# A change to a kernel

A Trainium2 kernel in raw Bass. Each change is traced through the code before it is run; then its result is given, and at the end why.

## The inputs

From the reference program:

~~~python
D_MODEL = 1024
BATCH = 1
SEQ = 256
DEPTH = 2
N_A_LAYERS = DEPTH // 2
N_B_LAYERS = DEPTH - N_A_LAYERS
N_DENSE = (DEPTH + 1) // 2
N_MOE = DEPTH // 2
SSM_WIDTH = D_MODEL
SSM_GROUP = 16
SSM_GROUPS = SSM_WIDTH // SSM_GROUP
SSM_STATE = 64
SSM_CHUNK = 128
DT_MIN = 1e-3
DT_MAX = 1e-1
N_HEADS = 8
QK_NOPE_DIM = 128
QK_ROPE_DIM = 64
V_HEAD_DIM = 128
QK_HEAD_DIM = QK_NOPE_DIM + QK_ROPE_DIM
Q_LORA_RANK = 384
KV_LORA_RANK = 256
ROPE_THETA = 10000.0
Q_BLOCK = 128
SOFTMAX_SCALE = QK_HEAD_DIM ** -0.5
D_FF = 2816
N_EXPERTS = 8
TOP_K = 2
EXPERT_FF = 3584
MOE_BLOCK = 128
NORM_EPS = 1e-6
kernel_name = 'hybrid_s5_mla_moe_yoco'
~~~

The reference program's inputs, by name, type and shape:

~~~text
x: float32 [1, 256, 1024]
c: float32 [1, 1024]
positions: int32 [1, 256]
ada_w: float32 [2, 1024, 6144]
ada_b: float32 [2, 6144]
norm_mix_pre: float32 [2, 1024]
norm_mix_post: float32 [2, 1024]
norm_ffn_pre: float32 [2, 1024]
norm_ffn_post: float32 [2, 1024]
ssm_w_in: float32 [1, 1024, 1024]
ssm_log_step: float32 [1, 64]
ssm_a_re: float32 [1, 64, 64]
ssm_a_im: float32 [1, 64, 64]
ssm_b_re: float32 [1, 64, 64, 16]
ssm_b_im: float32 [1, 64, 64, 16]
ssm_c_re: float32 [1, 64, 16, 64]
ssm_c_im: float32 [1, 64, 16, 64]
ssm_d: float32 [1, 1024]
ssm_w_out: float32 [1, 1024, 2048]
kv_ada_w: float32 [1024, 2048]
kv_ada_b: float32 [2048]
kv_norm: float32 [1024]
mla_w_dkv: float32 [1024, 320]
mla_kv_norm: float32 [256]
mla_w_ukv: float32 [256, 2048]
mla_w_dq: float32 [1, 1024, 384]
mla_q_norm: float32 [1, 384]
mla_w_uq: float32 [1, 384, 1536]
mla_w_o: float32 [1, 1024, 1024]
ffn_w_gu: float32 [1, 1024, 5632]
ffn_w_down: float32 [1, 2816, 1024]
moe_router: float32 [1, 1024, 8]
moe_w_gu: float32 [1, 8, 1024, 7168]
moe_w_down: float32 [1, 8, 3584, 1024]
~~~

## The kernel

This version passes the check below. Parts that the changes do not touch are left out, as marked.

~~~python
import concourse.bass as bass
from concourse import mybir
from contextlib import ExitStack
import numpy as np
FP32 = mybir.dt.float32
FP32R = mybir.dt.float32r
I32 = mybir.dt.int32
U32 = mybir.dt.uint32
ALU = mybir.AluOpType
ACT = mybir.ActivationFunctionType
AX = mybir.AxisListType
P = 128
D = 1024
T = 256
TB = T // P
KD = D // P
BANK = 512
# ... lines 18 to 22 left out
PAIRS_KT = PAIRS // KD
CHUNK = 128
WORK = 14000
HEADS, NOPE, ROPE, VD = 8, 128, 64, 128
# ... lines 27 to 32 stand in the diff
E_GROUPS = EFF // FG
SLOTS_E = P
ITEMS = EXPERTS + 3
E_TILES = E_GROUPS + E_GROUPS // 2
QUARTER = WCOLS // 4
Q_OUT = 0
Q_FFN = 4 * 4
Q_EXP = Q_FFN + 4 * 16 + 2
E_QUARTERS = 4 * E_TILES
SPLIT0 = WORK - 8 * QUARTER
C_ID, C_MASK, C_TRI, C_ONES, C_IOTA, C_FREQ = 0, 128, 256, 384, 512, 640
C_STEP = 672
C_N = 800
V_MIXPRE, V_MIXPOST, V_FFNPRE, V_FFNPOST = 0, 16, 32, 48
V_KVNORM, V_KVLORA, V_QNORM, V_SSMD, V_ADAB, V_C = 64, 72, 74, 77, 85, 197
# ... lines 48 to 79 left out
    tiles = [("ada", i, WCOLS) for i in range(4)]
# ... lines 81 to 90 left out
    tiles += [("wo", i, WCOLS) for i in range(2)]
    return tiles
def build(nc, a, out):
    ctx = ExitStack()
    sems = {}
    def S(name):
        if name not in sems:
            sems[name] = ctx.enter_context(nc.semaphore(name))
        return sems[name]
    at_byte = {}
    def sb(name, cols, dt=FP32, rows=P):
        at_byte[name] = -(-nc.sbuf_base // 32) * 32
        return ctx.enter_context(nc.sbuf_tensor(name, [rows, cols], dt))
    TILES = tile_list()
    N0 = len(TILES)
    AT = {(w, i): n for n, (w, i, _) in enumerate(TILES)}
    SUMMED = [AT["ada", t] for t in DVE_ADA]
    def tile_done(n):
        if n in SUMMED:
            return S("ada_summed"), SUMMED.index(n) + 1
        return S("tile_used"), n + 1 - sum(m < n for m in SUMMED)
    with ctx:
        ring = sb("ring", SLOTS * WCOLS)
        cons = sb("cons", C_N)
# ... lines 115 to 130 left out
        idx8 = sb("idx8", TB * 8, U32)
        reg_i = sb("reg_i", 16, I32)
# ... lines 133 to 139 left out
        psum = ctx.enter_context(nc.psum_tensor("psum", [P, 8 * BANK], FP32))
        ident = cons[:, C_ID:C_ID + P]
        ones = cons[:, C_ONES:C_ONES + P]
        iota = cons[:, C_IOTA:C_IOTA + P]
        def bank(b, o=0, n=BANK, p0=0, p1=P):
            return psum[p0:p1, b * BANK + o:b * BANK + o + n]
# ... lines 146 to 148 left out
            def take(self, n):
                self.at += n
                assert self.at <= WORK, self.at
                return work[:, self.at - n:self.at]
# ... lines 153 to 155 left out
        def cols(ap, o, n=1):
            return ap[:, o:o + n]
# ... lines 158 to 171 left out
        sums = [cols(g_im, 0, BANK), cols(g_im, BANK, BANK), tabs[1][0], tabs[1][1], cols(g_im, 0, BANK)]
# ... lines 173 to 186 left out
        krT = m.take(T)
        cqT = m.take(3 * T)
        kT = m.take(HEADS * T)
        vv = m.take(TB * HEADS * VD)
# ... lines 191 to 198 stand in the diff
        m = Area()
        e_sg = m.take(2 * FG)
        e_h = m.take(2 * FG)
        e_hi, e_lo = (rounded(f"e_{n}", "work", m.skip(4 * P), 4 * P) for n in ("hi", "lo"))
        xe_hi, xe_lo = (rounded(f"xe_{n}", "work", m.skip(KD * P), KD * P) for n in ("hi", "lo"))
        pm = m.take(TB * P)
        pT = rounded("pT_e", "work", m.skip(T), T)
# ... lines 206 to 208 left out
        acc = hT
        lg = m.take(TB * 8)
        mx = m.take(TB * 8)
        ixf = m.take(TB * 8)
# ... lines 213 to 219 stand in the diff
        eid = m.take(8)
        silu_tab = m.take(1)
        assert m.at <= SPLIT0
        block = ctx.enter_context(nc.Block())
# ... lines 224 to 227 left out
        NORMS = {"mix0": 0, "mix0p": 4, "ffn0": 8, "ffn0p": 12, "mix1": 16, "kvl": 20, "ql": 24,
                 "mix1p": 28, "ffn1": 32, "ffn1p": 36}
        SQUARED = {"mix0": 1, "ffn0": 2, "ffn0p": 4, "mix1": 5, "kvl": 6, "ql": 7, "mix1p": 9, "ffn1": 10, "ffn1p": 11}
        NORMED = {"mix0": 1, "ffn0": 2, "mix1": 3, "kvl": 5, "ql": 7, "ffn1": 8}
        TURNED = ["mix0", "ffn0", "mix1", "ffn1"]
        MODULATED = ["mix0", "ffn0", "mix1", "kv", "ffn1"]
        RESIDUALS = ["mix0p", "ffn0p", "mix1p", "ffn1p"]
        ACT_SLICES, DVE_SLICES = (0, 1, 4, 5), (2, 3, 6, 7)
        @block.sync
        def _(sp):
            sp.dma_start(vec[:, :], a["vec"]).then_inc(S("vec_loaded"), 16)
            sp.dma_start(cons[:, :], a["cons"]).then_inc(S("cons_loaded"), 16)
            sp.dma_start(x[:, :].rearrange("p (b d) -> p b d", b=TB),
                         a["x"].rearrange("(b p) d -> p b d", p=P)).then_inc(S("x_loaded"), 16)
            for n, (w, i, c) in enumerate(TILES):
                if n >= SLOTS:
                    sp.wait_ge(*tile_done(n - SLOTS))
# ... lines 245 to 249 left out
            def expert_tiles(j, e):
                for t in range(E_TILES):
                    kind, g = tile_order(E_GROUPS)[t]
                    n = N0 + t
                    sp.wait_ge(S("tile_used"), tile_done(n - SLOTS)[1] + E_TILES * j)
                    src = a["e_gu"][e, g, :, :] if kind == "gu" else a["e_dn"][e, g, :, :]
                    sp.dma_start(tile(n), src).then_inc(S(f"tile_loaded{n % SLOTS}"), 16)
            with sp.Fori(0, EXPERTS) as j:
                expert_tiles(j, j)
            sp.wait_ge(S("items_ready"), 1)
            n_items = sp.value_load(reg_i[0:1, 0:1], min_val=EXPERTS, max_val=ITEMS)
# ... lines 261 to 271 left out
        def _(act):
# ... lines 273 to 276 left out
            def squares(tag, src, junk, wait, n, src1=None):
# ... lines 278 to 280 left out
                act.activation(junk, src, ACT.Square, accum_out=cols(stat, k)).then_inc(S("squares"), 1)
# ... lines 282 to 285 left out
            def normed(tag):
                k = NORMS[tag] + 2
                act.wait_ge(S("rstd"), k // 4 + 1)
                act.activation(cols(xn, D, D), cols(x, D, D), ACT.Copy, scale=cols(stat, k + 1)
                               ).then_inc(S("normed_act"), 1)
            def modulate(turned, scale, shift, dst):
                for k in ACT_SLICES:
                    act.wait_ge(S("turned"), 4 * TURNED.index(turned) + k // 2 + 1)
                    act.activation(cols(dst, k * T, T), bank(k // 2, (k % 2) * T, T), ACT.Identity,
                                   scale=cols(mcol, scale + k), bias=cols(adaC, shift + k)
                                   ).then_inc(S("mod_act"), 1)
            def ada_row(i, t):
                act.wait_ge(*tile_done(AT["ada", t]))
                if i >= 1:
                    act.wait_ge(S("ada_turned"), i)
                act.activation(rowbuf[0:1, :], bank(6 + i % 2, 0, BANK, 0, 1), ACT.Copy).then_inc(S("ada_row"), 1)
# ... lines 302 to 308 left out
            act.activation(q[5], q[3], ACT.Sin, scale=0.5).then_inc(S("theta_sin"), 1)
# ... lines 310 to 314 left out
            act.activation(cols(rope, 64, 64), rp[0], ACT.Sin, scale=TWO_PI).then_inc(S("rope_tab"), 1)
            act.activation(cols(rope, 0, 64), rp[1], ACT.Sin, scale=TWO_PI).then_inc(S("rope_tab"), 1)
            def tables(k):
# ... lines 318 to 324 left out
                act.activation(sin, ph_a, ACT.Sin, scale=TWO_PI).then_inc(S("table"), 1)
                act.activation(ph_b, ph_a, ACT.Abs).then_inc(S("phase_abs"), 1)
                act.wait_ge(S("phase_abs"), k + 1)
                act.activation(cos, ph_b, ACT.Sin, scale=-TWO_PI, bias=half_pi).then_inc(S("table"), 1)
            tables(0)
            act.wait_ge(S("blocks_loaded"), 16)
            act.activation(c_im, c_im, ACT.Copy, scale=-1.0).then_inc(S("c_negated"), 1)
            act.wait_ge(*tile_done(AT["w_in", 1]))
            for k in ACT_SLICES:
                act.activation(cols(hT, k * T, T), bank(k // 2, (k % 2) * T, T), ACT.Copy).then_inc(S("u_act"), 1)
            act.wait_ge(S("bb_turned"), 4)
            act.activation(bbT[1], psum[:, 6 * BANK:8 * BANK], ACT.Copy).then_inc(S("bbT_im"), 1)
            act.activation(cn_re, c_re, ACT.Copy, scale=-1.0).then_inc(S("c_negated"), 1)
# ... lines 338 to 354 left out
            def split(q0, n, o, quarters, j=0, first=0):
                for i in range(first, quarters):
                    qn = q0 + i
                    if i == first:
                        act.wait_ge(S(f"tile_loaded{n % SLOTS}"), 16 * (n // SLOTS + 1) + j * 16 * (E_TILES // SLOTS))
                    if qn >= 4:
                        act.wait_ge(S("quarter_used"), qn - 3 + j * E_QUARTERS)
                    act.activation(w_hi[qn % 4][:, :], tile(n, i * QUARTER, QUARTER), ACT.Copy
                                   ).then_inc(S("w_hi"), 1)
            split(Q_OUT, AT["w_out", 0], 0, 4)
            for i in range(4):
                if i < 3:
                    split(Q_OUT + 4 * (i + 1), AT["w_out", i + 1], 0, 4)
# ... lines 368 to 373 left out
                for b in range(TB if i >= 1 else 0):
# ... lines 375 to 377 left out
                    act.activation(cols(f_h, b * FG, FG), cols(zz, b * D + (i - 1) * FG, FG), ACT.Square,
                                   accum_out=cols(z_squares, 4 * b + i - 1)).then_inc(S("z_squares"), 1)
            act.activation(cols(tab_junk, 10), cols(ones, 0), ACT.Sqrt)
            root("mix0p")
            split(Q_FFN, AT["ffn_gu", 0], 0, 4)
            squares("ffn0", cols(x, 0, D), cols(hsT, 0, D), "residual_pool", 1)
            normed("ffn0")
            act.wait_ge(S("gates"), 2)
# ... lines 386 to 393 stand in the diff
                wide = blocks_ * P
                def used(kind, g):
                    return q0 + quarters_before(groups, kind, g) + (4 if kind == "gu" else 2) + j * E_QUARTERS
                def part(kind, g, i0=0, i1=4):
                    q1 = q0 + quarters_before(groups, kind, g)
                    if kind == "gu":
                        split(q1, n0 + place(groups, kind, g), 0, i1, j, i0)
                    else:
                        h = 2 * (g % 2)
                        split(q1 - h, n0 + place(groups, kind, g // 2), 0, h + 2, j, h)
                def silu(g):
                    act.wait_ge(S("quarter_used"), used("gu", g))
                    for b in range(blocks_):
                        if blocks_ == 2:
                            if g >= 1:
                                act.wait_ge(S(tag + "_h"), 2 * g - 1 + b)
                            src, dst = bank(2 * (g % 2) + b, 0, FG), cols(sg, b * FG, FG)
                        else:
                            if g >= 2:
                                act.wait_ge(S(tag + "_h"), g - 1 + j * groups)
                            src, dst = bank(g % 2, 0, FG), cols(sg, (g % 2) * FG, FG)
                        act.activation(dst, src, ACT.Silu).then_inc(S(tag + "_silu"), 1)
                def turned(g):
# ... lines 417 to 419 left out
                    act.activation(h_hi[:, (g % 2) * 2 * wide:(g % 2 + 1) * 2 * wide],
                                   bank(TURN_BANK[blocks_][g % 2], 0, 2 * wide),
                                   ACT.Copy).then_inc(S(tag + "_hi"), 1)
# ... lines 423 to 431 left out
                for g in range(groups):
# ... lines 433 to 442 left out
                    if g + 2 == groups and blocks_ == 1:
                        item_tokens(j + 1)
            swiglu("f", TB, F_GROUPS, f_hi, f_sg, AT["ffn_gu", 0], Q_FFN, 0)
# ... lines 446 to 448 left out
            normed("mix1")
# ... lines 450 to 453 left out
            for k in range(2):
                act.wait_ge(S("ckv_turned"), 1)
                act.activation(cols(ckvT, k * T, T), bank(2, k * T, T), ACT.Copy, scale=cols(vec, V_KVLORA + k)
                               ).then_inc(S("ckvT"), 1)
            squares("ql", cols(cq, 0, QLORA), cols(xn, 0, QLORA), "cq", 1)
            for k in range(3):
                act.wait_ge(S("cq_turned"), 1)
                act.activation(cols(cqT, k * T, T), psum[:, 3 * BANK + k * T:3 * BANK + (k + 1) * T], ACT.Copy,
                               scale=cols(vec, V_QNORM + k)).then_inc(S("cqT"), 1)
            for i in range(8):
                act.wait_ge(S("kq"), i + 1)
                dst = kT if i < 4 else qT
# ... lines 466 to 489 stand in the diff
                    act.activation(cols(xeT, k * P, P), psum[:, 6 * BANK + k * P:6 * BANK + (k + 1) * P],
                                   ACT.Identity, scale=cols(mcol, 32 + k), bias=cols(adaC, 48 + A_SHF + k)
                                   ).then_inc(S("xe_act"), 1)
                act.wait_ge(S("xe_act"), 4 * j + 4)
                act.activation(xe_hi[:, 0:BANK], cols(xeT, 0, BANK), ACT.Copy).then_inc(S("xe_hi"), 1)
                act.wait_ge(S("xe_dve"), 4 * j + 4)
                act.activation(xe_hi[:, BANK:D], cols(xeT, BANK, BANK), ACT.Copy).then_inc(S("xe_hi"), 1)
            def gated_result(j):
                act.wait_ge(S("quarter_used"), Q_EXP + E_QUARTERS * j)
                act.wait_ge(S("gate_s"), j + 1)
# ... lines 500 to 505 stand in the diff
                    swiglu("e", 1, E_GROUPS, e_hi, e_sg, N0, Q_EXP, j)
                with act.Else():
                    act.nop()
            gated_result(n_items)
            squares("ffn1p", cols(acc, 0, D), cols(hsT, 0, D), "experts_done", 1)
        @block.gpsimd
        def _(pool):
            def phases(k):
                if k >= 1:
                    pool.wait_ge(S("table"), 2 * k)
                step_ = cols(cons, C_STEP, CHUNK).unsqueeze(1).broadcast_to([P, PAIRS_KT, CHUNK])
                pool.tensor_tensor(ph_a.rearrange("p (q t) -> p q t", t=CHUNK),
                                   turns[:, PAIRS_KT * k:PAIRS_KT * (k + 1)].unsqueeze(2)
                                   .broadcast_to([P, PAIRS_KT, CHUNK]), step_, ALU.mult
                                   ).then_inc(S("phase_step"), 1)
                pool.wait_ge(S("phase_step"), 2 * k + 1)
                pool.tensor_scalar(ph_b, ph_a, MAGIC, MAGIC, ALU.add, ALU.subtract).then_inc(S("phase_step"), 1)
                pool.wait_ge(S("phase_step"), 2 * k + 2)
                pool.tensor_tensor(ph_a, ph_a, ph_b, ALU.subtract).then_inc(S("phase"), 1)
# ... lines 525 to 539 left out
            for i in range(3):
                pool.wait_ge(S("scaled"), i + 1)
                src = (zz, hsT, hsT)[i]
                pool.tensor_tensor(cols(x, 0, D), cols(x, 0, D), cols(src, 0, D), ALU.add
                                   ).then_inc(S("residual_pool"), 1)
            pool.wait_ge(S("items_ready"), 1)
            n_items = pool.value_load(reg_i[0:1, 0:1], min_val=EXPERTS, max_val=ITEMS)
            def item_tokens(j):
                for c in range(2):
                    pool.wait_ge(S("xe_hi"), 2 * j + c + 1)
                    pool.tensor_tensor(xe_lo[:, c * BANK:(c + 1) * BANK], cols(xeT, c * BANK, BANK),
                                       xe_hi[:, c * BANK:(c + 1) * BANK], ALU.subtract).then_inc(S("xe_lo"), 1)
# ... lines 552 to 558 left out
        def _(dve):
            chained = [0]
            def link(ins):
                chained[0] += 1
                ins.then_inc(S("dve_chain"), 1)
                dve.wait_ge(S("dve_chain"), chained[0])
            def mean_root(tag, width, src=None, junk=None, meanwhile=lambda: None):
                k = NORMS[tag]
                if src is not None:
                    link(dve.scalar_tensor_tensor(junk, src, 1.0, src, ALU.mult, ALU.mult,
                                                  accum_out=cols(stat, k + 1)))
# ... lines 570 to 575 left out
                dve.reciprocal(cols(stat, k + 2, 2), cols(stat, k, 2)).then_inc(S("rstd"), 1)
                dve.wait_ge(S("rstd"), k // 4 + 1)
            def normed(tag):
                mean_root(tag, D, cols(x, D, D), cols(xn, D, D))
                dve.tensor_scalar(cols(xn, 0, D), cols(x, 0, D), cols(stat, NORMS[tag] + 2), None, ALU.mult
                                  ).then_inc(S("normed"), 1)
            def latent_normed(tag, src, width, step):
                mean_root(tag, width, cols(src, step, width), cols(xn, 512, width))
                for b in range(TB):
                    dve.tensor_scalar(cols(src, b * step, width), cols(src, b * step, width),
                                      cols(stat, NORMS[tag] + 2 + b), None, ALU.mult).then_inc(S("normed"), 1)
            def modulate(turned, scale, shift, dst):
                for k in DVE_SLICES:
                    dve.wait_ge(S("turned"), 4 * TURNED.index(turned) + k // 2 + 1)
                    dve.tensor_scalar(cols(dst, k * T, T), bank(k // 2, (k % 2) * T, T), cols(mcol, scale + k),
                                      cols(adaC, shift + k), ALU.mult, ALU.add).then_inc(S("mod_dve"), 1)
# ... lines 592 to 634 left out
            dve.memset(half_pi, float(np.pi / 2)).then_inc(S("half_pi"), 1)
# ... lines 636 to 702 left out
            dve.wait_ge(*tile_done(AT["w_in", 1]))
# ... lines 704 to 713 left out
            def slice_sum(t):
                dve.wait_ge(S("sum_turned"), DVE_ADA.index(t))
# ... lines 716 to 767 left out
            def split(q0, n, quarters, j=0, first=0, last=True):
                for i in range(first, quarters):
                    qn = q0 + i
                    dve.wait_ge(S("w_hi"), qn + 1 + j * E_QUARTERS)
                    ins = dve.tensor_tensor(w_lo[qn % 4][:, :], tile(n, i * QUARTER, QUARTER), w_hi[qn % 4][:, :],
                                            ALU.subtract)
                    ins.then_inc(S("w_lo"), 1)
                if last:
                    dve.wait_ge(S("w_lo"), q0 + quarters + j * E_QUARTERS)
                    dve.nop().then_inc(S("tile_used"), 1)
            for k in range(KD):
# ... lines 779 to 781 left out
                dve.tensor_tensor(s_lo[:, k * T:(k + 1) * T], cols(hT, k * T, T), s_hi[:, k * T:(k + 1) * T],
                                  ALU.subtract).then_inc(S("s_lo"), 1)
            split(Q_OUT, AT["w_out", 0], 4)
            ada_cols(4, ADA_TILES, ADA_TILES - len(DVE_ADA), len(DVE_ADA))
            for dst, scale, gain in ((8, A_SCF, V_FFNPRE), (16, 48 + A_SCM, V_MIXPRE + 8), (24, A_KV + 8, V_KVNORM),
                                     (32, 48 + A_SCF, V_FFNPRE + 8)):
                gains(dst, scale, gain).then_inc(S("mcols"), 1)
# ... lines 789 to 793 left out
            for i in range(4):
                if i < 3:
                    split(Q_OUT + 4 * (i + 1), AT["w_out", i + 1], 4)
# ... lines 797 to 801 left out
            for b in range(TB):
                last = cols(zz, b * D + 3 * FG, FG)
                link(dve.scalar_tensor_tensor(cols(f_h, 2 * FG + b * FG, FG), last, 1.0, last, ALU.mult, ALU.mult,
                                              accum_out=cols(z_squares, 4 * b + 3)))
            dve.wait_ge(S("z_squares"), 3 * TB)
            link(dve.reduce_sum(cols(stat, NORMS["mix0p"], TB), z_squares[:, :].rearrange("p (b i) -> p b i", b=TB), AX.X))
# ... lines 808 to 821 stand in the diff
                    q1 = q0 + quarters_before(groups, kind, g)
                    if kind == "gu":
                        split(q1, n0 + place(groups, kind, g), i1, j, i0, i1 == 4)
                    else:
                        h = 2 * (g % 2)
                        split(q1 - h, n0 + place(groups, kind, g // 2), h + 2, j, h, g % 2 == 1 or g == groups - 1)
# ... lines 828 to 835 left out
                def turned(g):
                    dve.wait_ge(S(tag + "_hi"), g + 1 + j * groups)
                    o = (g % 2) * 2 * wide_
                    dve.tensor_tensor(h_lo[:, o:o + 2 * wide_], bank(TURN_BANK[blocks_][g % 2], 0, 2 * wide_),
                                      h_hi[:, o:o + 2 * wide_], ALU.subtract).then_inc(S(tag + "_lo"), 1)
# ... lines 841 to 877 left out
            def turn(dst1, dst2, x1, x2, b, lead, t1, t2):
                c_, s_ = cols(rope, b * HALF, HALF), cols(rope, 64 + b * HALF, HALF)
                if lead:
                    c_, s_ = (v_.unsqueeze(1).broadcast_to([P, lead, HALF]) for v_ in (c_, s_))
# ... lines 882 to 898 left out
            dve.tensor_copy(krT, bank(3, 0, T)).then_inc(S("krT"), 1)
            latent_normed("ql", cq, QLORA, QLORA)
            for i in range(TB * 2):
                dve.wait_ge(S("v_kv"), i + 1)
                dve.tensor_copy(cols(vv, i * BANK, BANK), bank(4 + i)).then_inc(S("vv"), 1)
            heads = lambda ap, o: ap.rearrange("p (h d) -> p h d", h=HEADS)[:, :, o:o + HALF]
            rt = [cols(xn, i * 256, 256).rearrange("p (h d) -> p h d", h=HEADS) for i in range(2)]
            for b in range(TB):
                dve.wait_ge(S("qr_"), b + 1)
                dst = cols(qr, b * 512, 512)
                turn(heads(dst, 0), heads(dst, HALF), heads(bank(4 + b), 0), heads(bank(4 + b), HALF), b, HEADS,
                     rt[0], rt[1])
                dve.nop().then_inc(S("qr"), 1)
# ... lines 912 to 1001 stand in the diff
                    dve.tensor_scalar(cols(xeT, k * P, P), psum[:, 6 * BANK + k * P:6 * BANK + (k + 1) * P],
                                      cols(mcol, 32 + k), cols(adaC, 48 + A_SHF + k), ALU.mult, ALU.add
                                      ).then_inc(S("xe_dve"), 1)
            def item_places(j):
                for b in range(TB):
                    col = b * (ITEMS + 1) + j
                    col = slice(col, col + 1) if isinstance(j, int) else bass.ds(col, 1)
# ... lines 1009 to 1014 stand in the diff
                dve.tensor_copy(gate_s, bank(3, 0, 1)).then_inc(S("gate_s"), 1)
            def gated_result(j):
                dve.wait_ge(S("quarter_used"), Q_EXP + E_QUARTERS * j)
# ... lines 1018 to 1021 left out
                dve.scalar_tensor_tensor(ye_lo[:, BANK:D], bank(5), gate_s, ye_hi[:, BANK:D], ALU.mult,
                                         ALU.subtract).then_inc(S("ye_lo"), 1)
                dve.wait_ge(S("ye_hi"), j + 1)
                dve.scalar_tensor_tensor(ye_lo[:, 0:BANK], bank(4), gate_s, ye_hi[:, 0:BANK], ALU.mult,
                                         ALU.subtract).then_inc(S("ye_lo"), 1)
            def add_result(j):
                for i in range(4):
                    dve.wait_ge(S("combined"), 4 * j + i + 1)
# ... lines 1030 to 1039 stand in the diff
                    dve.memset(tmp8, 0.0)
                with dve.Else():
                    dve.nop()
            gated_result(n_items)
            add_result(n_items)
            dve.nop().then_inc(S("experts_done"), 1)
            mean_root("ffn1p", D, cols(acc, D, D), cols(hsT, D, D))
            dve.wait_ge(S("gates"), 4)
            for b in range(TB):
                k = NORMS["ffn1p"] + 2
                link(dve.scalar_tensor_tensor(cols(acc, b * D, D), cols(acc, b * D, D), cols(stat, k + b),
                                              psum[:, 0:2 * BANK], ALU.mult, ALU.mult))
                dve.tensor_tensor(cols(x, b * D, D), cols(x, b * D, D), cols(acc, b * D, D), ALU.add
                                  ).then_inc(S("result"), 1)
        @block.tensor
        def _(pe):
            def turned(tag, src):
                for k in range(KD):
                    for b in range(TB):
                        if k == 0:
                            pe.wait_ge(*((S("normed"), NORMED[tag]) if b == 0 else
# ... lines 1061 to 1087 left out
            def modulated(tag):
                pe.wait_ge(S("mod_act"), 4 * MODULATED.index(tag) + 4)
                pe.wait_ge(S("mod_dve"), 4 * MODULATED.index(tag) + 4)
            def gates(i, b0):
                for k in range(KD):
                    mm = pe.matmul(bank(b0 + k // 4, (k % 4) * P, P), cols(gcol, i * KD + k).broadcast_to([P, P]),
                                   ident, start=True, stop=True)
# ... lines 1095 to 1241 left out
            for tag, name, done, width in (("kv", "dkv", "ckr", KVLORA + ROPE), ("mix1", "dq", "cq_", QLORA)):
                src = hsT if tag == "kv" else hT
# ... lines 1244 to 1254 left out
            for _ in range(2):
                pe.nop().then_inc(S("tile_used"), 1)
            W3 = KVLORA + 2 * ROPE
            pe.wait_ge(S("normed"), NORMED["kvl"])
# ... lines 1259 to 1263 left out
            pe.wait_ge(S("normed"), NORMED["ql"])
            pe.wait_ge(S("krT"), 1)
# ... lines 1266 to 1270 left out
            for i in range(8):
# ... lines 1272 to 1274 left out
                src = ckvT if key else cqT
# ... lines 1276 to 1278 left out
                if i == 4:
# ... lines 1280 to 1288 left out
                    pe.wait_ge(S("vv"), 4)
                    pe.nop().then_inc(S("tile_used"), 1)
# ... lines 1291 to 1293 left out
                for h in range(2):
                    for k in range(kk):
                        mm = pe.matmul(bank(i % 2, h * T, T), tile(n, k * width + (2 * (i % 4) + h) * P, P),
                                       cols(src, k * T, T), start=(k == 0), stop=(k == kk - 1))
                mm.then_inc(S("kq"), 1)
            pe.wait_ge(S("kq_out"), 8)
            pe.nop().then_inc(S("tile_used"), 1)
            n = AT["uqr", 0]
# ... lines 1302 to 1308 left out
            pe.nop().then_inc(S("tile_used"), 1)
            for b in range(TB):
                for k in range(4):
                    mm = pe.transpose(bank(6 + b, k * P, P), cols(qr, b * 512 + k * P, P), ident)
# ... lines 1313 to 1349 stand in the diff
            tile_wait(pe, n + 1)
            for b in range(TB):
                for c in range(2):
                    for k in range(KD):
                        mm = pe.matmul(bank(4 + 2 * b + c), cols(oT, k * T + b * P, P),
# ... lines 1355 to 1361 left out
            for b in range(TB):
# ... lines 1363 to 1365 left out
                mm.then_inc(S("logits"), 1)
            pe.wait_ge(S("chosen"), 1)
            tri = cols(cons, C_TRI, P)
            m0, m1 = cols(msel, 0, 8), cols(msel, 8, 8)
            for dst, parts in ((0, ((tri, m0),)), (8, ((tri, m1), (ones, m0))), (16, ((ones, m0), (ones, m1)))):
# ... lines 1371 to 1378 stand in the diff
                    for b in range(TB):
                        mm = pe.matmul(psum[:, 6 * BANK + k * P:6 * BANK + (k + 1) * P],
                                       cols(xn, b * D + k * P, P), cols(pm, b * P, P),
                                       start=(b == 0), stop=(b == TB - 1))
                    if k % 4 == 3:
                        mm.then_inc(S("dispatched"), 1)
            def turn_places(j):
                for b in range(TB):
                    pe.transpose(bank(2, b * P, P), cols(pm, b * P, P), ident)
# ... lines 1388 to 1391 left out
            def combine(j):
                pe.wait_ge(S("ye_lo"), 2 * (j + 1))
                pe.wait_ge(S("pT_e"), j + 1)
                for i in range(4):
                    b, c = divmod(i, 2)
                    for part in (ye_hi, ye_lo):
                        mm = pe.matmul(bank(COMB[i]), pT[:, b * P:(b + 1) * P], part[:, c * BANK:(c + 1) * BANK],
# ... lines 1399 to 1404 stand in the diff
                    swiglu("e", 1, E_GROUPS, xe_hi, xe_lo, P, e_h, e_hi, e_lo, Q_EXP, j)
                with pe.Else():
                    pe.nop()
            gates(3, 0)
            combine(n_items)
# ... lines 1410 to 1460 left out
        "ffn_gu": column_tiles(paired(i["ffn_w_gu"][0], DFF), BANK),
# ... lines 1462 to 1467 left out
        "wo": row_tiles(i["mla_w_o"][0], 512),
# ... lines 1469 to 1482 left out
~~~

## The check

Each version is built for the chip and then run in the instruction-level simulator with its race detector on. The run must end, and the outputs must be finite and agree with the reference within bounds. A version can fail by a data race, a semaphore race, a deadlock, NaN or inf, wrong values, a read of memory that it has not written, or a refusal by the build. The simulator fills memory that was never written with NaN and refuses most reads of bytes that still belong to an earlier tile.

## Change 1, to the kernel above

~~~diff
--- before.py
+++ after.py
@@ -27,6 +27,8 @@
 QLORA, KVLORA = 384, 256
 SCALE = float((NOPE + ROPE) ** -0.5)
 HALF = ROPE // 2
+STEPS = [(0, 0, 4, P), (0, 1, 4, P)] + [(1, h, 2, 2 * P) for h in (0, 1, 4, 5)]
+STEP_AT = [sum(st[2] for st in STEPS[:s]) for s in range(len(STEPS) + 1)]
 DFF, EXPERTS, EFF = 2816, 8, 3584
 FG = 256
 F_GROUPS = DFF // FG
@@ -191,8 +193,8 @@
         qT = m.take(HEADS * T)
         qr = m.take(TB * HEADS * ROPE)
         qrT = m.take(4 * T)
-        sc_ = m.take(2 * T)
-        probT = m.take(2 * T)
+        sc_ = m.take(2 * BANK)
+        probT = m.take(2 * BANK)
         ratmp = m.take(256)
         smx = m.take(64)
         oT = hsT
@@ -213,7 +215,7 @@
         oh1, oh2, msel, gsel, posn = (m.take(TB * 8) for _ in range(5))
         gg = m.take(3 * TB)
         cnt, over, incl, rank, ones8 = (m.take(8) for _ in range(5))
-        sel = m.take(3 * 8)
+        sel, tmp24 = m.take(3 * 8), m.take(3 * 8)
         tmp8 = m.take(8)
         posj = m.take(TB * (ITEMS + 1))
         gj = m.take(TB * (ITEMS + 1))
@@ -386,8 +388,10 @@
             act.activation(cols(zz, 0, D), psum[:, 4 * BANK:6 * BANK], ACT.Copy).then_inc(S("gate_row"), 1)
             modulate("ffn0", 8, A_SHF, hT)
             for k in range(KD):
-                act.wait_ge(S("mod_act"), 8)
-                act.wait_ge(S("mod_dve"), 8)
+                if k in ACT_SLICES:
+                    act.wait_ge(S("mod_act"), 4 + ACT_SLICES.index(k) + 1)
+                else:
+                    act.wait_ge(S("mod_dve"), 4 + DVE_SLICES.index(k) + 1)
                 act.wait_ge(S("turned"), 8)
                 act.activation(s_hi[:, k * T:(k + 1) * T], cols(hT, k * T, T), ACT.Copy).then_inc(S("s_hi"), 1)
             def swiglu(tag, blocks_, groups, h_hi, sg, n0, q0, j):
@@ -466,24 +470,29 @@
                 act.activation(cols(dst, (i % 4) * 2 * T, 2 * T), bank(i % 2), ACT.Copy).then_inc(S("kq_out"), 1)
             act.wait_ge(S("gates"), 3)
             act.activation(cols(xn, D, D), psum[:, 6 * BANK:8 * BANK], ACT.Copy).then_inc(S("gate_row"), 1)
-            for i in range(TB * HEADS):
-                act.wait_ge(S("score_max"), i + 1)
-                nk = P * (i // HEADS + 1)
-                act.activation(cols(sc_, (i % 2) * T, nk), cols(sc_, (i % 2) * T, nk), ACT.Exp, scale=SCALE,
-                               bias=cols(smx, 16 + i), accum_out=cols(smx, 32 + i)).then_inc(S("score_exp"), 1)
-                act.wait_ge(S("p_turned"), i + 1)
-                act.activation(cols(probT, (i % 2) * T, nk), bank(2 + i % 2, 0, nk), ACT.Copy).then_inc(S("pT"), 1)
-            act.wait_ge(*tile_done(AT["wo", 1]))
+            def exps(s):
+                blk, h0, n, nk = STEPS[s]
+                act.wait_ge(S("score_max"), s + 1)
+                for h in range(n):
+                    sc = cols(sc_, (s % 2) * BANK + h * nk, nk)
+                    i = STEP_AT[s] + h
+                    act.activation(sc, sc, ACT.Exp, scale=SCALE, bias=cols(smx, 16 + i), accum_out=cols(smx, 32 + i)
+                                   ).then_inc(S("score_exp"), 1)
+            exps(0)
+            for s in range(len(STEPS)):
+                if s + 1 < len(STEPS):
+                    exps(s + 1)
+                act.wait_ge(S("p_turned"), s + 1)
+                if s >= 2:
+                    act.wait_ge(S("o"), s - 1)
+                act.activation(cols(probT, (s % 2) * BANK, BANK), bank(2 + s % 2), ACT.Copy).then_inc(S("pT"), 1)
             squares("mix1p", psum[:, 4 * BANK:6 * BANK], cols(hsT, 0, D), *tile_done(AT["wo", 1]),
                     psum[:, 6 * BANK:8 * BANK])
             squares("ffn1", cols(x, 0, D), cols(xn, 0, D), "residual_pool", 3)
             normed("ffn1")
             modulate("ffn1", 32, 48 + A_SHF, hT)
-            for b in range(TB):
-                act.wait_ge(S("top_gap"), b + 1)
-                act.activation(cols(gg, b), cols(gg, b), ACT.Exp).then_inc(S("gap_exp"), 1)
-            act.wait_ge(S("items_ready"), 1)
-            n_items = act.value_load(reg_i[0:1, 0:1], min_val=EXPERTS, max_val=ITEMS)
+            act.wait_ge(S("top_gap"), 1)
+            act.activation(cols(gg, 0, TB), cols(gg, 0, TB), ACT.Exp).then_inc(S("gap_exp"), 1)
             def item_tokens(j):
                 act.wait_ge(S("dispatched"), 2 * j + 1)
                 for k in range(KD // 2):
@@ -500,6 +509,8 @@
                 act.wait_ge(S("xe_lo"), 2 * (j + 1))
                 act.activation(ye_hi[:, 0:BANK], bank(4), ACT.Copy, scale=gate_s).then_inc(S("ye_hi"), 1)
             item_tokens(0)
+            act.wait_ge(S("items_ready"), 1)
+            n_items = act.value_load(reg_i[0:1, 0:1], min_val=EXPERTS, max_val=ITEMS)
             with act.Fori(0, ITEMS) as j:
                 with act.If(j < n_items):
                     act.activation(silu_tab, cols(cact, 0), ACT.Silu)
@@ -808,14 +819,14 @@
             mean_root("mix0p", D)
             dve.wait_ge(S("gates"), 1)
             residual("mix0p", [cols(zz, b * D, D) for b in range(TB)], psum[:, 6 * BANK:8 * BANK], zz)
+            normed("ffn0")
             split(Q_FFN, AT["ffn_gu", 0], 2, last=False)
-            normed("ffn0")
-            split(Q_FFN, AT["ffn_gu", 0], 4, first=2)
             modulate("ffn0", 8, A_SHF, hT)
             for k in range(KD):
                 dve.wait_ge(S("s_hi"), KD + k + 1)
                 dve.tensor_tensor(s_lo[:, k * T:(k + 1) * T], cols(hT, k * T, T), s_hi[:, k * T:(k + 1) * T],
                                   ALU.subtract).then_inc(S("s_lo"), 1)
+            split(Q_FFN, AT["ffn_gu", 0], 4, first=2)
             def swiglu(tag, blocks_, groups, h_, h_hi, h_lo, sg, n0, q0, j):
                 wide_ = blocks_ * P
                 def part(kind, g, i0=0, i1=4):
@@ -912,90 +923,48 @@
             for b in range(TB):
                 dve.wait_ge(S("qr_turned"), b + 1)
                 dve.tensor_copy(cols(qrT, b * 512, 512), bank(6 + b)).then_inc(S("qrT"), 1)
-            def out_head(i):
-                blk, h = divmod(i, HEADS)
-                dve.wait_ge(S("o"), i + 1)
-                dve.tensor_copy(cols(oT, h * T + blk * P, P), bank(4 + i % 2, 0, P)).then_inc(S("oT"), 1)
-            for i in range(TB * HEADS):
-                blk = i // HEADS
-                nk = P * (blk + 1)
-                dve.wait_ge(S("score"), i + 1)
-                s_ = cols(sc_, (i % 2) * T, nk)
-                if i >= 2:
-                    dve.wait_ge(S("p_turned"), i - 1)
-                dg = cols(sc_, (i % 2) * T + blk * P, P)
-                link(dve.tensor_tensor(dg, bank(i % 2, blk * P, P), cols(cons, C_MASK, P), ALU.add))
+            def step_max(s):
+                blk, h0, n, nk = STEPS[s]
+                i = STEP_AT[s]
+                dve.wait_ge(S("score"), s + 1)
+                if s >= 2:
+                    dve.wait_ge(S("p_turned"), s - 1)
+                sc = cols(sc_, (s % 2) * BANK, BANK).rearrange("p (h t) -> p h t", h=n)
+                ps = bank(s % 2).rearrange("p (h t) -> p h t", h=n)
                 if blk:
-                    link(dve.tensor_copy(cols(sc_, (i % 2) * T, P), bank(i % 2, 0, P)))
-                link(dve.reduce_max(cols(smx, i), s_, AX.X))
-                dve.tensor_scalar(cols(smx, 16 + i), cols(smx, i), -SCALE, None, ALU.mult
+                    link(dve.tensor_copy(sc[:, :, 0:P], ps[:, :, 0:P]))
+                link(dve.tensor_tensor(sc[:, :, nk - P:nk], ps[:, :, nk - P:nk],
+                                       cols(cons, C_MASK, P).unsqueeze(1).broadcast_to([P, n, P]), ALU.add))
+                link(dve.reduce_max(cols(smx, i, n), sc, AX.X))
+                dve.tensor_scalar(cols(smx, 16 + i, n), cols(smx, i, n), -SCALE, None, ALU.mult
                                   ).then_inc(S("score_max"), 1)
-                dve.wait_ge(S("score_exp"), i + 1)
-                link(dve.reciprocal(cols(smx, 48 + i), cols(smx, 32 + i)))
-                dve.tensor_scalar(s_, s_, cols(smx, 48 + i), None, ALU.mult).then_inc(S("probs"), 1)
-                if i >= 1:
-                    out_head(i - 1)
-            out_head(TB * HEADS - 1)
-            dve.wait_ge(*tile_done(AT["wo", 1]))
+            def step_probs(s):
+                blk, h0, n, nk = STEPS[s]
+                i = STEP_AT[s]
+                dve.wait_ge(S("score_exp"), STEP_AT[s + 1])
+                link(dve.reciprocal(cols(smx, 48 + i, n), cols(smx, 32 + i, n)))
+                sc = cols(sc_, (s % 2) * BANK, BANK).rearrange("p (h t) -> p h t", h=n)
+                dve.tensor_tensor(sc, sc, cols(smx, 48 + i, n).unsqueeze(2).broadcast_to([P, n, nk]), ALU.mult
+                                  ).then_inc(S("probs"), 1)
+            def step_out(s):
+                blk, h0, n, nk = STEPS[s]
+                dve.wait_ge(S("o"), s + 1)
+                dve.tensor_copy(oT.rearrange("p (h t) -> p h t", t=T)[:, h0:h0 + 2 * n - 1:2,
+                                                                  blk * P:(blk + 1) * P],
+                                bank(4 + s % 2, 0, n * P).rearrange("p (h t) -> p h t", h=n)).then_inc(S("oT"), 1)
+            step_max(0)
+            for s in range(len(STEPS)):
+                if s + 1 < len(STEPS):
+                    step_max(s + 1)
+                step_probs(s)
+                if s >= 1:
+                    step_out(s - 1)
+            step_out(len(STEPS) - 1)
             mean_root("mix1p", D)
             dve.wait_ge(S("gate_row"), 2)
             residual("mix1p", y_, cols(xn, D, D), hsT)
             normed("ffn1")
             modulate("ffn1", 32, 48 + A_SHF, hT)
-            dve.wait_ge(S("logits"), 2)
-            link(dve.memset(acc[:, :], 0.0))
-            link(dve.memset(ones8, 1.0))
-            link(dve.tensor_copy(lg, bank(4, 0, TB * 8)))
-            iota8 = cols(iota, 0, 8)
-            for b in range(TB):
-                o = b * 8
-                link(dve.max(cols(mx, o, 8), cols(lg, o, 8)))
-                link(dve.max_index(cols(idx8, o, 8), cols(mx, o, 8), cols(lg, o, 8)))
-                link(dve.tensor_copy(cols(ixf, o, 8), cols(idx8, o, 8)))
-                link(dve.tensor_scalar(cols(oh1, o, 8), iota8, cols(ixf, o), None, ALU.is_equal))
-                link(dve.tensor_scalar(cols(oh2, o, 8), iota8, cols(ixf, o + 1), None, ALU.is_equal))
-                link(dve.tensor_tensor(cols(msel, o, 8), cols(oh1, o, 8), cols(oh2, o, 8), ALU.add))
-                dve.tensor_tensor(cols(gg, b), cols(mx, o + 1), cols(mx, o), ALU.subtract).then_inc(S("top_gap"), 1)
-            dve.wait_ge(S("top_gap"), 2)
-            dve.nop().then_inc(S("chosen"), 1)
-            for b in range(TB):
-                o = b * 8
-                dve.wait_ge(S("gap_exp"), b + 1)
-                link(dve.tensor_scalar(cols(gg, TB + b), cols(gg, b), 1.0, None, ALU.add))
-                link(dve.reciprocal(cols(gg, TB + b), cols(gg, TB + b)))
-                link(dve.tensor_tensor(cols(gg, 2 * TB + b), cols(gg, TB + b), cols(gg, b), ALU.mult))
-                link(dve.tensor_scalar(cols(gsel, o, 8), cols(oh1, o, 8), cols(gg, TB + b), None, ALU.mult))
-                link(dve.scalar_tensor_tensor(cols(gsel, o, 8), cols(oh2, o, 8), cols(gg, 2 * TB + b),
-                                              cols(gsel, o, 8), ALU.mult, ALU.add))
-            dve.wait_ge(S("places"), 1)
-            link(dve.tensor_copy(cnt, bank(5, 2 * 8, 8)))
-            link(dve.scalar_tensor_tensor(posn, bank(5, 0, TB * 8), 1.0, msel, ALU.add, ALU.mult))
-            link(dve.tensor_scalar(over, cnt, float(P), None, ALU.is_gt))
-            link(dve.tensor_tensor_scan(incl, ones8, over, 0.0, ALU.mult, ALU.add))
-            link(dve.tensor_tensor(rank, incl, over, ALU.subtract))
-            link(dve.memset(eid, 0.0))
-            link(dve.tensor_scalar(cols(eid, 0), cols(incl, 7), float(EXPERTS), None, ALU.add))
-            for r in range(3):
-                link(dve.tensor_scalar(cols(sel, r * 8, 8), rank, float(r), None, ALU.is_equal))
-                link(dve.tensor_tensor(cols(sel, r * 8, 8), cols(sel, r * 8, 8), over, ALU.mult))
-                link(dve.tensor_tensor(tmp8, cols(sel, r * 8, 8), iota8, ALU.mult))
-                link(dve.reduce_sum(cols(eid, 1 + r), tmp8, AX.X))
-            link(dve.memset(posj, -1.0))
-            link(dve.memset(gj, 0.0))
-            for b in range(TB):
-                o = b * (ITEMS + 1)
-                link(dve.tensor_scalar(cols(posj, o, 8), cols(posn, b * 8, 8), -1.0, None, ALU.add))
-                link(dve.tensor_copy(cols(gj, o, 8), cols(gsel, b * 8, 8)))
-                for r in range(3):
-                    link(dve.tensor_tensor(tmp8, cols(sel, r * 8, 8), cols(posn, b * 8, 8), ALU.mult))
-                    link(dve.reduce_sum(cols(posj, o + 8 + r), tmp8, AX.X))
-                    link(dve.tensor_scalar(cols(posj, o + 8 + r), cols(posj, o + 8 + r), -1.0 - P, None, ALU.add))
-                    link(dve.tensor_tensor(tmp8, cols(sel, r * 8, 8), cols(gsel, b * 8, 8), ALU.mult))
-                    link(dve.reduce_sum(cols(gj, o + 8 + r), tmp8, AX.X))
-            link(dve.tensor_copy(reg_i[:, 0:1], cols(eid, 0)))
-            link(dve.tensor_copy(reg_i[:, 8:11], cols(eid, 1, 3)))
-            dve.nop().then_inc(S("items_ready"), 1)
-            n_items = dve.value_load(reg_i[0:1, 0:1], min_val=EXPERTS, max_val=ITEMS)
             def item_tokens(j):
                 dve.wait_ge(S("dispatched"), 2 * j + 2)
                 for k in range(KD // 2, KD):
@@ -1009,6 +978,65 @@
                     dve.tensor_scalar(cols(pm, b * P, P), iota, posj[:, col], None, ALU.is_equal
                                       ).then_inc(S("places_of_item"), 1)
                     dve.tensor_copy(cols(gate_t, b), gj[:, col]).then_inc(S("places_of_item"), 1)
+            dve.wait_ge(S("logits"), 2)
+            link(dve.memset(acc[:, :], 0.0))
+            link(dve.memset(ones8, 1.0))
+            link(dve.tensor_copy(lg, bank(4, 0, TB * 8)))
+            by_block = lambda ap: ap.rearrange("p (b e) -> p b e", b=TB)
+            iota8 = cols(iota, 0, 8)
+            iota8b = iota8.unsqueeze(1).broadcast_to([P, TB, 8])
+            for b in range(TB):
+                link(dve.max(cols(mx, b * 8, 8), cols(lg, b * 8, 8)))
+                link(dve.max_index(cols(idx8, b * 8, 8), cols(mx, b * 8, 8), cols(lg, b * 8, 8)))
+            gap = gg[:, 0:TB]
+            dve.tensor_tensor(gap.unsqueeze(2), by_block(mx)[:, :, 1:2], by_block(mx)[:, :, 0:1], ALU.subtract
+                              ).then_inc(S("top_gap"), 1)
+            link(dve.tensor_copy(ixf, idx8[:, :]))
+            for dst, c in ((oh1, 0), (oh2, 1)):
+                link(dve.tensor_tensor(by_block(dst), iota8b, by_block(ixf)[:, :, c:c + 1].broadcast_to([P, TB, 8]),
+                                       ALU.is_equal))
+            dve.tensor_tensor(msel, oh1, oh2, ALU.add).then_inc(S("chosen"), 1)
+            dve.wait_ge(S("chosen"), 1)
+            dve.wait_ge(S("gap_exp"), 1)
+            gate1, gate2 = cols(gg, TB, TB), cols(gg, 2 * TB, TB)
+            link(dve.tensor_scalar(gate1, gap, 1.0, None, ALU.add))
+            link(dve.reciprocal(gate1, gate1))
+            link(dve.tensor_tensor(gate2, gate1, gap, ALU.mult))
+            link(dve.tensor_tensor(by_block(gsel), by_block(oh1), gate1.unsqueeze(2).broadcast_to([P, TB, 8]),
+                                   ALU.mult))
+            link(dve.tensor_tensor(by_block(ixf), by_block(oh2), gate2.unsqueeze(2).broadcast_to([P, TB, 8]),
+                                   ALU.mult))
+            link(dve.tensor_tensor(gsel, gsel, ixf, ALU.add))
+            by_item = lambda ap: ap.rearrange("p (b i) -> p b i", b=TB)
+            link(dve.memset(posj, -1.0))
+            link(dve.memset(gj, 0.0))
+            link(dve.tensor_copy(by_item(gj)[:, :, 0:8], by_block(gsel)))
+            dve.wait_ge(S("places"), 1)
+            link(dve.scalar_tensor_tensor(posn, bank(5, 0, TB * 8), 1.0, msel, ALU.add, ALU.mult))
+            link(dve.tensor_scalar(by_item(posj)[:, :, 0:8], by_block(posn), -1.0, None, ALU.add))
+            item_places(0)
+            link(dve.tensor_copy(cnt, bank(5, 2 * 8, 8)))
+            link(dve.tensor_scalar(over, cnt, float(P), None, ALU.is_gt))
+            link(dve.tensor_tensor_scan(incl, ones8, over, 0.0, ALU.mult, ALU.add))
+            link(dve.tensor_tensor(rank, incl, over, ALU.subtract))
+            link(dve.tensor_scalar(cols(eid, 0), cols(incl, 7), float(EXPERTS), None, ALU.add))
+            by_rank = lambda ap: ap.rearrange("p (r e) -> p r e", r=3)
+            over_rank = lambda ap: ap.unsqueeze(1).broadcast_to([P, 3, 8])
+            link(dve.tensor_tensor(by_rank(sel), over_rank(rank), cols(iota, 0, 3).unsqueeze(2)
+                                   .broadcast_to([P, 3, 8]), ALU.is_equal))
+            link(dve.tensor_tensor(by_rank(sel), by_rank(sel), over_rank(over), ALU.mult))
+            link(dve.tensor_tensor(by_rank(tmp24), by_rank(sel), over_rank(iota8), ALU.mult))
+            link(dve.reduce_sum(cols(eid, 1, 3), by_rank(tmp24), AX.X))
+            link(dve.tensor_copy(reg_i[:, 0:1], cols(eid, 0)))
+            dve.tensor_copy(reg_i[:, 8:11], cols(eid, 1, 3)).then_inc(S("items_ready"), 1)
+            dve.wait_ge(S("items_ready"), 1)
+            item_tokens(0)
+            for b in range(TB):
+                for dst, src in ((posj, posn), (gj, gsel)):
+                    link(dve.tensor_tensor(by_rank(tmp24), by_rank(sel), over_rank(cols(src, b * 8, 8)), ALU.mult))
+                    link(dve.reduce_sum(cols(dst, b * (ITEMS + 1) + 8, 3), by_rank(tmp24), AX.X))
+            link(dve.tensor_scalar(by_item(posj)[:, :, 8:11], by_item(posj)[:, :, 8:11], -1.0 - P, None, ALU.add))
+            n_items = dve.value_load(reg_i[0:1, 0:1], min_val=EXPERTS, max_val=ITEMS)
             def turned_places(j):
                 dve.wait_ge(S("places_turned"), j + 1)
                 dve.tensor_copy(pT[:, :], bank(2, 0, T)).then_inc(S("pT_e"), 1)
@@ -1030,10 +1058,8 @@
                     dve.tensor_tensor(cols(acc, i * BANK, BANK), cols(acc, i * BANK, BANK), bank(COMB[i]),
                                       ALU.add).then_inc(S("added"), 1)
                 dve.wait_ge(S("added"), 4 * (j + 1))
-            item_places(0)
             dve.tensor_scalar(pT[:, :], cols(cons, 0, T), 0.0, None, ALU.mult).then_inc(S("pT_e"), 1)
             dve.memset(gate_s, 0.0).then_inc(S("gate_s"), 1)
-            item_tokens(0)
             with dve.Fori(0, ITEMS) as j:
                 with dve.If(j < n_items):
                     swiglu("e", 1, E_GROUPS, e_h, e_hi, e_lo, e_sg, N0, Q_EXP, j)
@@ -1313,37 +1339,44 @@
                 mm.then_inc(S("qr_turned"), 1)
             pe.wait_ge(S("qrT"), 2)
             gates(2, 6)
-            def scores(i):
-                blk, h = divmod(i, HEADS)
-                nk = P * (blk + 1)
-                if i >= 2:
-                    pe.wait_ge(S("score_max"), i - 1)
-                pe.matmul(bank(i % 2, 0, nk), cols(qT, h * T + blk * P, P), cols(kT, h * T, nk),
-                          start=True, stop=False)
-                r = slice(64 * (h % 2), 64 * (h % 2) + 64)
-                pe.matmul(bank(i % 2, 0, nk), qrT[r, blk * 512 + (h // 2) * P:blk * 512 + (h // 2 + 1) * P],
-                          krT[r, 0:nk], start=False, stop=True).then_inc(S("score"), 1)
-            def attend(i):
-                blk, h = divmod(i, HEADS)
-                pe.wait_ge(S("probs"), i + 1)
-                if i >= 2:
-                    pe.wait_ge(S("pT"), i - 1)
-                for kb in range(blk + 1):
-                    mm = pe.transpose(bank(2 + i % 2, kb * P, P), cols(sc_, (i % 2) * T + kb * P, P), ident)
+            def scores(s):
+                blk, h0, n, nk = STEPS[s]
+                if s >= 2:
+                    pe.wait_ge(S("score_max"), s - 1)
+                for h in range(h0, h0 + 2 * n, 2):
+                    dst = bank(s % 2, (h - h0) // 2 * nk, nk)
+                    pe.matmul(dst, cols(qT, h * T + blk * P, P), cols(kT, h * T, nk), start=True, stop=False)
+                    r = slice(64 * (h % 2), 64 * (h % 2) + 64)
+                    mm = pe.matmul(dst, qrT[r, blk * 512 + (h // 2) * P:blk * 512 + (h // 2 + 1) * P],
+                                   krT[r, 0:nk], start=False, stop=True)
+                mm.then_inc(S("score"), 1)
+            def turn_probs(s):
+                blk, h0, n, nk = STEPS[s]
+                pe.wait_ge(S("probs"), s + 1)
+                if s >= 2:
+                    pe.wait_ge(S("pT"), s - 1)
+                for c in range(BANK // P):
+                    mm = pe.transpose(bank(2 + s % 2, c * P, P), cols(sc_, (s % 2) * BANK + c * P, P), ident)
                 mm.then_inc(S("p_turned"), 1)
-                pe.wait_ge(S("pT"), i + 1)
-                if i >= 2:
-                    pe.wait_ge(S("oT"), i - 1)
-                for kb in range(blk + 1):
-                    mm = pe.matmul(bank(4 + i % 2, 0, P), cols(vv, kb * D + h * VD, VD),
-                                   cols(probT, (i % 2) * T + kb * P, P), start=(kb == 0), stop=(kb == blk))
+            def attend(s):
+                blk, h0, n, nk = STEPS[s]
+                pe.wait_ge(S("pT"), s + 1)
+                if s >= 2:
+                    pe.wait_ge(S("oT"), s - 1)
+                for h in range(n):
+                    for kb in range(blk + 1):
+                        mm = pe.matmul(bank(4 + s % 2, h * P, P), cols(vv, kb * D + (h0 + 2 * h) * VD, VD),
+                                       cols(probT, (s % 2) * BANK + (h * (blk + 1) + kb) * P, P),
+                                       start=(kb == 0), stop=(kb == blk))
                 mm.then_inc(S("o"), 1)
             scores(0)
-            for i in range(TB * HEADS):
-                if i + 1 < TB * HEADS:
-                    scores(i + 1)
-                attend(i)
-            pe.wait_ge(S("oT"), TB * HEADS)
+            scores(1)
+            for s in range(len(STEPS)):
+                turn_probs(s)
+                if s + 2 < len(STEPS):
+                    scores(s + 2)
+                attend(s)
+            pe.wait_ge(S("oT"), len(STEPS))
             n = AT["wo", 0]
             pe.wait_ge(S("gate_row"), 2)
             tile_wait(pe, n)
@@ -1371,8 +1404,6 @@
                 for i, (l, r) in enumerate(parts):
                     mm = pe.matmul(bank(5, dst, 8), l, r, start=(i == 0), stop=(i == len(parts) - 1))
             mm.then_inc(S("places"), 1)
-            pe.wait_ge(S("items_ready"), 1)
-            n_items = pe.value_load(reg_i[0:1, 0:1], min_val=EXPERTS, max_val=ITEMS)
             def dispatch(j):
                 pe.wait_ge(S("places_of_item"), 4 * (j + 1))
                 for k in range(KD):
@@ -1399,6 +1430,8 @@
                                        start=(part is ye_hi), stop=(part is ye_lo))
                     mm.then_inc(S("combined"), 1)
             dispatch(0)
+            pe.wait_ge(S("items_ready"), 1)
+            n_items = pe.value_load(reg_i[0:1, 0:1], min_val=EXPERTS, max_val=ITEMS)
             with pe.Fori(0, ITEMS) as j:
                 with pe.If(j < n_items):
                     pe.wait_ge(S("xe_lo"), 2 * (j + 1))
~~~

### Trace

1. Hunks in order.
 - Constants: new STEPS and STEP_AT.
 - Attention area: sc_ and probT grow from 2*T to 2*BANK columns.
 - Expert area: tmp24 added (24 columns).
 - ACT before the FFN: per-slice waits on mod_act and mod_dve before s_hi.
 - ACT attention: per-step exps and probT copies; the separate wait for tile wo 1 goes; one top_gap wait; items_ready wait moves behind item_tokens(0).
 - DVE before the FFN: normed("ffn0") first, quarters 2 and 3 split after s_lo.
 - DVE attention: step_max, step_probs, step_out on banks 0/1 and 4/5; the wo wait goes; routing batched over both blocks.
 - DVE/PE experts: item_places(0), dispatch(0) and item_tokens(0) move earlier.
 - PE attention: scores, turn_probs, attend per step.

2. STEPS: step 0 has heads 0,2,4,6 and step 1 has 1,3,5,7 of block 0; steps 2 to 5 have (0,2), (1,3), (4,6), (5,7) of block 1. All 16 pairs occur once. STEP_AT = 0,4,8,10,12,14,16. n*nk is 512 in each step, one bank. smx uses 16+i, 32+i, 48+i with i ≤ 15, within 64.

3. Space. From krT to smx: 256+768+2048+2048+2048+1024+1024+1024+1024+256+64 = 11584 columns of WORK = 14000, leaving 2416 for the earlier takes. Those takes are left out, so the total cannot be formed; tmp24 adds 96 bytes. The printed lines show no overflow.

4. Pre-FFN waits. MODULATED.index("ffn0") is 1, so mod_act stands at 4 after mix0. For k=0 the wait is 5, for k=5 it is 8; k=2 waits mod_dve 5, k=7 waits 8. Each names the slice's own writer. Can the DVE reorder lock? ACT runs split(Q_FFN) for four quarters before squares("ffn0"), needing quarter_used up to 16, which is the w_out work whose w_lo quarters were split earlier. DVE normed then needs squares and root from ACT, and its own rstd. DVE's s_lo needs s_hi, which needs both modulations, already issued. The last split waits w_lo ≥ q0+4 and gives tile_used. No cycle.

5. Attention order by hand.
 - DVE: max0, max1, probs0, max2, probs1, out0, max3, probs2, out1, ...
 - ACT: exp0, exp1, copy0, exp2, copy1, exp3, copy2.
 - PE: scores0, scores1, turn0, scores2, attend0, turn1, scores3, attend1, turn2, scores4.
 max2 needs score 3 and p_turned 1: scores2 and turn0 both precede attend0, and scores2 needs score_max 1 only. copy0 needs exp1, whose score_max 2 comes from max1, before probs0. attend0 needs pT 1. copy1 needs exp2 (max2 done) and p_turned 2 from turn1, which needs probs 2, from score_exp 8. max3 needs score 4, after turn1 and score_max 2. Step 5: exp5 needs max5, whose p_turned 4 and score 6 come from turn3 and scores5. The tail closes with out5 and oT 6, which PE awaits. No cycle.

6. Buffer reuse.
 - Score bank s%2: scores(s) waits score_max s-1, given by the last instruction of max(s-2), after linked reads.
 - sc_ half: max(s) waits p_turned s-1, so the transposes of s-2 are complete.
 - Bank 2+s%2: turn(s) waits pT s-1.
 - probT half: the copy waits o ≥ s-1.
 - Bank 4+s%2: attend(s) waits oT s-1.
 Each count names step s-2. Do several start=True groups in one bank lose data? The Trainium skill says first_mm clears bits, not data, and breaks a group only if it is still open; each head stops before the next starts, so no partial sum is lost.

7. Row tiles: the 64-row matmul starts at partition 0 or 64. The skill's PSUM page warns that different row tiles must not write one bank at once. Each step keeps one parity, and neighbouring steps use different banks, so the two 64-row tiles do not share a bank at that time.

8. Layout. For block 0, chunk c is head c; for block 1, chunk h*2+kb. attend reads (h*(blk+1)+kb)*P, the same, with vv at kb*D+(h0+2h)*VD. step_out slices 0:7:2, 1:8:2 and 5:8:2, giving the right heads. Mask lies on the last P keys: the diagonal block in both cases. All 512 columns are written before exp. DVE operations take one PSUM input each. `oT.rearrange` is called on hsT, whose declaration is left out; other sites write `x[:, :].rearrange`. Whether a bare tensor accepts it is not shown as a fault.

9. Removed wo waits. ACT's `squares("mix1p", ..., *tile_done(AT["wo", 1]), ...)` still carries that semaphore and count; the body is left out. It uses hsT, which is oT, as junk, so the wait matters and remains passed. DVE's mean_root("mix1p") has SQUARED 9, after both squares, hence after PE; its waiting lines are left out. The residual follows rstd.

10. Routing. top_gap is now one increment for both columns of gg; ACT waits 1, and DVE waits gap_exp 1. msel increments chosen itself, and both DVE and PE wait for it. ixf is reused only after oh1 and oh2, linked. sel compares rank with iota 0,1,2; eid 1:4, posj 8:11 and gj 8:11 reduce the same products as before. eid columns 4 to 7 lose their memset, but the printed lines read only 0 and 1:4. The first reg_i copy is linked and the second gives items_ready, so all loads see both.

11. Early dispatch. Is item 0 ready before posj is complete? Its columns 0 and 12 come from the linked tensor_scalar, and gj's from a linked copy. Four places_of_item increments release PE, which writes banks 6 and 7; their former readers finished before ffn1. DVE's later bank 5 read does not touch those banks. ACT reads bank 6 after dispatched 1; DVE reads bank 7 after 2. ACT's wait for xe_dve 4 is met by DVE item_tokens(0), which follows items_ready but does not need ACT. Pool's xe_lo follows items_ready. The extra posj columns are linked before the loop. pm of item 0 is not rewritten before dispatch. Bank 5 is rewritten only behind xe_lo, after the cnt copy.

12. No printed line yields a fault. The riskiest new access is ACT's rewrite of a probT half two steps on, closed by `act.wait_ge(S("o"), s - 1)`; next is early item_places(0), closed by the linked posj write. What remains open is the unseen area total and the hsT declaration. The forecast is that the change passes.

Verdict before the run: it passes the check (chance of passing: 80 in 100).

### Result

The version passed the check.

## Why change 1 passed

A near version failed with a data race:

~~~text
PsumBankConflict: PSUM bank conflict (core 0): PE WRITE(psum) and the earlier PE WRITE(psum) both use PSUM bank 0, partitions 0-31, and nothing orders them: the earlier instruction is PE instruction #1688 and engine PE is only synchronized with PE instructions through #1678. PSUM collision: two Tensor Engine matmuls from different row tiles (stationary operands at SBUF partitions 0 and 64, tiling mode 64x128) write the same PSUM bank quadrant (partitions 0-127 and 0-127) without ordering. The PE array runs different row tiles of one tiling mode concurrently; on trn2 this is NRT error 1004 (PSUM_COLLISION) at 4 or more fp32 columns per matmul and silently wrong sums at 1-2 columns.
[cut]
~~~

From that version to this one (the hunks that bear on the fault; 5 others are left out):

~~~diff
--- before.py
+++ after.py
@@ -28,5 +28,6 @@
 SCALE = float((NOPE + ROPE) ** -0.5)
 HALF = ROPE // 2
-STEPS = [(0, 0, 4, P), (0, 4, 4, P)] + [(1, h, 2, 2 * P) for h in range(0, HEADS, 2)]
+STEPS = [(0, 0, 4, P), (0, 1, 4, P)] + [(1, h, 2, 2 * P) for h in (0, 1, 4, 5)]
+STEP_AT = [sum(st[2] for st in STEPS[:s]) for s in range(len(STEPS) + 1)]
 DFF, EXPERTS, EFF = 2816, 8, 3584
 FG = 256
@@ -1342,6 +1344,6 @@
                 if s >= 2:
                     pe.wait_ge(S("score_max"), s - 1)
-                for h in range(h0, h0 + n):
-                    dst = bank(s % 2, (h - h0) * nk, nk)
+                for h in range(h0, h0 + 2 * n, 2):
+                    dst = bank(s % 2, (h - h0) // 2 * nk, nk)
                     pe.matmul(dst, cols(qT, h * T + blk * P, P), cols(kT, h * T, nk), start=True, stop=False)
                     r = slice(64 * (h % 2), 64 * (h % 2) + 64)
~~~

It could most easily have broken in `scores`, where one step now writes several heads into one bank, `bank(s % 2, (h - h0) // 2 * nk, nk)`, with no wait between them. The rope matmul reads 64 rows, `r = slice(64 * (h % 2), 64 * (h % 2) + 64)`, so head parity picks the row tile at partition 0 or 64.

`STEPS` together with `for h in range(h0, h0 + 2 * n, 2)` keeps one parity per step: heads 0,2,4,6, then 1,3,5,7, then (0,2), (1,3), (4,6), (5,7). Steps s and s+1 use different banks, so in these steps bank 0 takes only even heads and bank 1 only odd heads; from step 2 on, step s also waits `score_max` s-1 before it reuses the bank of step s-2.

The near version ran consecutive heads, `range(h0, h0 + n)`, putting both parities in one bank. Its message names row tiles at partitions 0 and 64 writing bank 0; the pair is likely two rope matmuls of neighbouring heads in one step. The rule, that different row tiles of one tiling mode may not write one bank quadrant unordered, comes from the message and from the Trainium skill's PSUM page. `STEP_AT` is also new in the printed hunks. Five other hunks are left out; in the version that passed, the `vv` offset and the strided `oT` slice follow the new head order.

On a chip. No chip run of this version is shown, and a pass in the simulator leaves that open.

The trace in hindsight. The forecast was right. Step 7 decided it: each step keeps one parity, and neighbouring steps use different banks. It did not say that each bank keeps one parity over all six steps, even heads in bank 0 and odd heads in bank 1; step 6 quotes the `score_max` wait that guards the reuse of a bank.

Step 11's "does not need ACT" holds only for ACT's own `item_tokens(0)`: DVE has waited for `gap_exp` before, which ACT gives earlier in its program, so the order stands. 

Steps 3, 8 and 9 rested on left-out lines: the area total, the declaration behind `oT`, and the bodies of `squares` and `mean_root`. The pass settles the build doubts of 3 and 8 and shows no race from 9 in the simulator.

To carry over. When several small-K matmuls of one tiling mode are batched into one PSUM bank and quadrant, check that the stationary operands of those issued without a wait or an explicit drain between them start in the same row tile, and that a wait or an explicit drain separates the tiles when the bank is reused.
